# A change to a kernel

A Trainium2 kernel in Tile. Each change is traced through the code before it is run; then its result is given, and at the end why.

## The inputs

From the reference program:

~~~python
D_MODEL = 1024
BATCH = 1
SEQ = 512
DEPTH = 1
HEAD_DIM = 64
N_FOX_HEADS = 8
N_NSA_HEADS = 8
N_NSA_KV = 2
NSA_GROUP = N_NSA_HEADS // N_NSA_KV
FOX_WIDTH = N_FOX_HEADS * HEAD_DIM
NSA_WIDTH = N_NSA_HEADS * HEAD_DIM
MIX_WIDTH = FOX_WIDTH + NSA_WIDTH
KV_WIDTH = N_NSA_KV * HEAD_DIM
CMP_LEN = 32
CMP_STRIDE = 16
CMP_HIDDEN = 256
SEL_LEN = 64
SEL_TOPK = 16
WINDOW = 512
Q_BLOCK = 128
SEL_Q_BLOCK = 64
D_FF = 4 * D_MODEL
ROPE_THETA = 10000.0
EPS = 1e-6
NEG = -1e30
FORCE_BONUS = 1e4
IN_SIZES = [FOX_WIDTH, FOX_WIDTH, FOX_WIDTH, N_FOX_HEADS,
            NSA_WIDTH,
            KV_WIDTH, KV_WIDTH,
            KV_WIDTH, KV_WIDTH,
            KV_WIDTH, KV_WIDTH,
            3 * N_NSA_HEADS]
N_IN = sum(IN_SIZES)
kernel_name = "hymba_fox_nsa_hybrid_layer"
_drawn_inputs = setup_inputs
def setup_inputs(seed: int = 0) -> dict:
    key = jax.random.key(seed)
    ks = jax.random.split(key, 24)
    nrm = lambda k, shape, fan: jax.random.normal(k, shape, jnp.float32) * (fan ** -0.5)
    gain = lambda k, shape: 1.0 + 0.02 * jax.random.normal(k, shape, jnp.float32)
    small = lambda k, shape: 0.01 * jax.random.normal(k, shape, jnp.float32)
    L = DEPTH
    return {
        "x": jax.random.normal(ks[0], (BATCH, SEQ, D_MODEL), jnp.float32),
        "g_attn": gain(ks[1], (L, D_MODEL)),
        "w_in": nrm(ks[2], (L, D_MODEL, N_IN), D_MODEL),
        "b_f": jax.random.uniform(ks[3], (L, N_FOX_HEADS), jnp.float32, 1.0, 5.0),
        "b_gate": small(ks[4], (L, 3 * N_NSA_HEADS)),
        "cmpk_pe": 0.1 * jax.random.normal(ks[5], (L, CMP_LEN, HEAD_DIM), jnp.float32),
        "cmpk_w1": nrm(ks[6], (L, CMP_LEN * HEAD_DIM, CMP_HIDDEN), CMP_LEN * HEAD_DIM),
        "cmpk_b1": small(ks[7], (L, CMP_HIDDEN)),
        "cmpk_w2": nrm(ks[8], (L, CMP_HIDDEN, HEAD_DIM), CMP_HIDDEN),
        "cmpk_b2": small(ks[9], (L, HEAD_DIM)),
        "cmpv_pe": 0.1 * jax.random.normal(ks[10], (L, CMP_LEN, HEAD_DIM), jnp.float32),
        "cmpv_w1": nrm(ks[11], (L, CMP_LEN * HEAD_DIM, CMP_HIDDEN), CMP_LEN * HEAD_DIM),
        "cmpv_b1": small(ks[12], (L, CMP_HIDDEN)),
        "cmpv_w2": nrm(ks[13], (L, CMP_HIDDEN, HEAD_DIM), CMP_HIDDEN),
        "cmpv_b2": small(ks[14], (L, HEAD_DIM)),
        "g_fox": gain(ks[15], (L, FOX_WIDTH)),
        "g_nsa": gain(ks[16], (L, NSA_WIDTH)),
        "w_out": nrm(ks[17], (L, MIX_WIDTH, D_MODEL), MIX_WIDTH),
        "g_mlp": gain(ks[18], (L, D_MODEL)),
        "w_up": nrm(ks[19], (L, D_MODEL, D_FF), D_MODEL),
        "w_down": nrm(ks[20], (L, D_FF, D_MODEL), D_FF),
        "g_final": gain(ks[21], (D_MODEL,)),
    }
def setup_inputs(seed=0):
    import zlib
    import numpy as np
    out = dict(_drawn_inputs(seed))
    spreads = {}
    factors = {'b_gate': 22.968,
     'cmpk_pe': 4.236,
     'cmpk_b1': 29.959,
     'cmpk_b2': 22.641,
     'cmpv_b1': 7.964,
     'cmpv_b2': 4.281,
     'g_fox': 70.728,
     'g_nsa': 72.661,
     'g_mlp': 14.045,
     'g_final': 21.904}
    for name, (base, spread) in spreads.items():
        noise = np.random.default_rng([zlib.crc32(name.encode()), seed]).standard_normal(out[name].shape)
        drawn = base * np.exp(spread * noise) if base else spread * noise
        out[name] = __import__('jax').numpy.asarray(drawn.astype(out[name].dtype))
    for name, factor in factors.items():
        out[name] = (out[name] * factor).astype(out[name].dtype)
    return out
~~~

## The kernel

This version passes the check below. Parts that the changes do not touch are left out, as marked.

~~~python
import math
from collections import deque
from contextlib import ExitStack
import numpy as np
import concourse.bass as bass
import concourse.tile as tile
from concourse import mybir
F32 = mybir.dt.float32
F32R = mybir.dt.float32r
AF = mybir.ActivationFunctionType
ALU = mybir.AluOpType
P = 128
D = 1024
S = 512
NT = 4
NK = 8
DH = 64
NSTK = 20
NWARM = 10
AHEAD = 14
CMP = {1: ((0, 0),), 2: ((0, 1),), 8: ((1, 0),), 9: ((1, 1),)}
FILL = [3, 3, 2, 4, 4, 4, 4, 3, 3, 2] + [4] * 15
ON_POOL = {11, 14, 17, 19, 20} | set(range(22, 32))
BIG = 1e30
EPS = 1e-6
GELU_C = math.sqrt(2.0 / math.pi)
C_GA, C_GM, C_GF, C_GN, C_BFG, C_PEK, C_PEV, C_SEL = 0, 8, 16, 20, 24, 25, 41, 57
C_ID = 72
C_MASK = C_ID + 128
C_MC = C_MASK + 512
C_CQ = C_MC + 128
C_CK = C_CQ + 512
C_CC = C_CK + 512
C_B1 = C_CC + 128
C_B2 = C_B1 + 512
C_W2 = C_B2 + 128
C_END = C_W2 + 256
def hybrid_layer(tc, x, xT, wp, wfg, cst, gfin, out):
    nc = tc.nc
    uid = [0]
    def nm(s):
        uid[0] += 1
        return f"{s}_{uid[0]}"
    def f32(ap):
        return ap.bitcast(F32)
    stacks = {}
    def open_pool(name, side, **kw):
        stacks[name] = ExitStack()
        return stacks[name].enter_context(tc.tile_pool(name=name, bufs=1, side=side, reuse_waits="tile", **kw))
    def close_pool(*names):
        for n in names:
            stacks.pop(n).close()
# ... lines 53 to 57 left out
    nc.scalar.preload_act_table_set("natural_log_exp_and_others")
    cp = open_pool("cp", "left")
    pp = open_pool("pp", "left")
    xp = open_pool("xs", "left")
    rp = open_pool("ringA", "right")
    fvp = open_pool("foxv", "right")
    atp = open_pool("att", "right")
    psum = ExitStack()
    psp = psum.enter_context(tc.tile_pool(name="psp", bufs=1, space=bass.MemoryType.PSUM))
    n_banks = {"S": 3, "T": 2, "O": 2, "acc": 1}
    def stk(n, dt=F32R):
        return pp.tile([P, S], dt, tag="stk", name=nm(n), bufs=NSTK)
    def big(n, dt=F32R):
        return xp.tile([P, 8, S], dt, tag="big", name=nm(n), bufs=2)
    def t6(n, shape, dt=F32):
        return atp.tile(shape, dt, tag="t6", name=nm(n), bufs=4)
    def t8(n, dt=F32R):
        return atp.tile([P, 4, S], dt, tag="t8", name=nm(n), bufs=2)
    def w2k(n, dt=F32):
        return atp.tile([P, S], dt, tag="w2", name=nm(n), bufs=4)
    def sp3(n, dt=F32):
        return atp.tile([P, S], dt, tag="sp3", name=nm(n), bufs=2)
    def bank(tag):
        return psp.tile([P, 512], F32, tag=tag, name=nm(tag), bufs=n_banks[tag])
    def sub(eng, o, a, b):
        eng.tensor_tensor(o, a, b, op=ALU.subtract)
    next_piece = [0]
    class Ring:
        def __init__(self, pool, nh, nr, parts):
            self.pool, self.nh, self.nr, self.parts = pool, nh, nr, parts
            self.raws, self.queue, self.defer, self.auto = deque(), deque(), None, 0
        def fetch(self, between=None):
            i = next_piece[0]
            next_piece[0] += 1
            raw = self.pool.tile([P, 1024], F32, tag="wr", name=nm("wr"), bufs=self.nr)
            self.raws.append((i, raw))
            for k in range(2 if between else 1):
                c = slice(512 * k, 512 * k + 512) if between else slice(0, 1024)
                nc.sync.dma_start(raw[:, c], wp[i, :, c])
                if between:
                    between(k)
        def split(self):
            if not self.raws:
                self.fetch()
            i, raw = self.raws[0]
            if not self.queue or len(self.queue[-1][0]) == self.parts:
                self.queue.append(([], []))
            w = self.queue[-1]
            n = 1024 // self.parts
            c = slice(n * len(w[0]), n * len(w[0]) + n)
            hi = self.pool.tile([P, n], F32R, tag="wh", name=nm("wh"), bufs=self.nh * self.parts)
            lo = self.pool.tile([P, n], F32R, tag="wl", name=nm("wl"), bufs=self.nh * self.parts)
            w[0].append(hi)
            w[1].append(lo)
            last = len(w[0]) == self.parts
            def low():
                sub(nc.gpsimd if i in ON_POOL else nc.vector, lo, raw[:, c], f32(hi))
                if last and self.auto:
                    self.fetch()
            high = lambda: nc.scalar.activation(hi, raw[:, c], AF.Copy)
            if self.defer is None:
                high()
                low()
            else:
                self.defer.append((high, low))
            if last:
                self.raws.popleft()
        def ahead(self, n=1):
            for _ in range(n * self.parts):
                self.split()
        def piece(self):
            if not self.queue:
                self.ahead()
            return self.queue.popleft()
    ring = Ring(rp, 3, 2, 2)
    def part(w, a, n):
        k, c = divmod(a, 1024 // len(w[0]))
        return w[0][k][:, c:c + n], w[1][k][:, c:c + n]
    def mm3(ps, lh, ll, rh, rl, first, last):
        nc.tensor.matmul(ps, lh, rh, start=first, stop=False)
        nc.tensor.matmul(ps, ll, rh, start=False, stop=False)
        nc.tensor.matmul(ps, lh, rl, start=False, stop=last)
    def rsqrt(ss, scale, n, rname):
        v = cp.tile([P, n], F32, tag=f"rv{n}", name=nm("rv"), bufs=2)
        r = cp.tile([P, n], F32, tag=rname, name=nm(rname))
        t = cp.tile([P, n], F32, tag=f"rt{n}", name=nm("rt"), bufs=2)
        nc.vector.tensor_scalar(v, ss, scale, EPS, op0=ALU.mult, op1=ALU.add)
        nc.scalar.activation(t, v, AF.Ln)
        nc.scalar.activation(r, t, AF.Exp, scale=-0.5)
        nc.vector.tensor_mul(t, r, r)
        nc.vector.tensor_mul(t, t, v)
        nc.vector.tensor_scalar(t, t, -0.5, 1.5, op0=ALU.mult, op1=ALU.add)
        nc.vector.tensor_mul(r, r, t)
        return r
    warm = w2k("warm")[:, 0:P]
    nc.gpsimd.memset(warm, 0.0)
    ps = bank("acc")
    for _ in range(NWARM):
        nc.tensor.matmul(ps[:, 0:P], warm, warm, start=True, stop=True)
    c1 = cp.tile([P, C_ID], F32, name="c1")
    nc.scalar.dma_start(c1, cst[:, 0:C_ID])
    ga, gm = c1[:, C_GA:C_GA + 8], c1[:, C_GM:C_GM + 8]
    gf, gn = c1[:, C_GF:C_GF + 4], c1[:, C_GN:C_GN + 4]
    bfg = c1[0:32, C_BFG:C_BFG + 1]
    pek, pev = c1[:, C_PEK:C_PEK + 16], c1[:, C_PEV:C_PEV + 16]
    xh, xl = big("xh"), big("xl")
    def load_x(k0, n):
        raw = t6("xr", [P, 2, S])
        nc.sync.dma_start(raw[:, 0:n, :], xT[:, k0:k0 + n, :])
        for k in range(n):
            kt = k0 + k
            nc.scalar.activation(xh[:, kt, :], raw[:, k, :], AF.Copy, scale=ga[:, kt:kt + 1])
            nc.vector.scalar_tensor_tensor(xl[:, kt, :], raw[:, k, :], ga[:, kt:kt + 1], f32(xh[:, kt, :]),
                                           op0=ALU.mult, op1=ALU.subtract)
    def natural_piece(banks, w, m, ks=(0, 1)):
        for k in ks:
            kt = 2 * m + k
            for tb in range(NT):
                tok = slice(tb * P, tb * P + P)
                mm3(banks[tb], xh[:, kt, tok], xl[:, kt, tok], *part(w, k * 512, 512), kt == 0, kt == 7)
    def trans_unit(ps, w, kts=range(NK)):
        for kt in kts:
            mm3(ps, *part(w, kt * P, P), xh[:, kt, :], xl[:, kt, :], kt == 0, kt == 7)
    def rope(outt, ps, tab, tb, nh, dup=False):
        w = nh * 64
        v = ps[:, 0:w].rearrange("p (h d) -> p h d", d=64)
        t1 = w2k("rt1")[:, 0:w].rearrange("p (h d) -> p h d", d=64)
        t2 = sp3("rt2")[:, 0:w].rearrange("p (h d) -> p h d", d=64)
        nc.vector.tensor_tensor(t1, v, tab[:, tb, 0, :].unsqueeze(1).to_broadcast([P, nh, 64]), op=ALU.mult)
        for a in range(2):
            o = slice(32 * a, 32 * a + 32)
            i = slice(32 - 32 * a, 64 - 32 * a)
            nc.vector.tensor_tensor(t2[:, :, o], v[:, :, i], tab[:, tb, 1, o].unsqueeze(1).to_broadcast([P, nh, 32]),
                                    op=ALU.mult)
        if dup:
            t1, t2 = [t.unsqueeze(2).to_broadcast([P, nh, 2, 64]) for t in (t1, t2)]
        nc.gpsimd.tensor_tensor(outt, t1, t2, op=ALU.add)
    def q_stack(A, B, src, eng=None):
        nc.scalar.activation(A[0:64, :], src[0:64, :], AF.Copy)
        nc.scalar.activation(B[64:128, :], src[64:128, :], AF.Copy)
        sub(eng or nc.vector, A[64:128, :], src[0:64, :], f32(A[0:64, :]))
        sub(eng or nc.vector, B[0:64, :], src[64:128, :], f32(B[64:128, :]))
    def norm_row():
        ps = bank("T")
        for tb in range(NT):
            nc.tensor.transpose(ps[:, tb * P:tb * P + P], r1[:, tb:tb + 1].to_broadcast([P, P]), ident)
        nc.scalar.activation(rb, ps, AF.Copy)
    def cc(a, n):
        return c3[:, a - C_CC:a - C_CC + n]
    def q_trans(pr):
        ps = bank("T")
        for tb in range(NT):
            nc.tensor.transpose(ps[:, tb * P:tb * P + P], qn[:, tb, 2 * pr:2 * pr + 2, :].rearrange("p h d -> p (h d)"), ident)
        q_stack(QS[2 * pr], QS[2 * pr + 1], ps)
    def cmp_in(which):
        pe = (pek, pev)[which]
        xf = t6("xf", [P, 16, 2, 32])
        t = XX[which]
        nc.gpsimd.memset(xf[:, :, :, 31:32], 0.0)
        for g in range(2):
            src = bass.AP(tensor=t.tensor, offset=t[:, g, 0:1].offset, ap=[list(t.ap[0]), [1, 16], [8, 31]])
            nc.vector.tensor_tensor(xf[:, :, g, 0:31], src, pe.unsqueeze(2).to_broadcast([P, 16, 31]), op=ALU.add)
        yield
        xv = xf.rearrange("p l g n -> p l (g n)")
        ch = t8("ch").rearrange("p k s -> p (k s)").rearrange("p (l c) -> p l c", l=16)
        CH.append(ch)
        nc.scalar.activation(ch[:, :, 0:64], xv, AF.Copy)
        sub(nc.vector, ch[:, :, 64:128], xv, f32(ch[:, :, 0:64]))
        yield
    cbank, cmps = {}, {}
    def cmp_first(p):
        which = p // 4
        if p % 4 == 0:
            cbank[which] = bank(("acc", "T")[which])
        ps = cbank[which][:, 0:256]
        w = ring.piece()
        for k in range(4):
            kt = 4 * (p % 4) + k
            wh, wl = part(w, 256 * k, 256)
            nc.tensor.matmul(ps, CH[which][:, kt, :], wh, start=kt == 0, stop=False)
            nc.tensor.matmul(ps, CH[which][:, kt, :], wl, start=False, stop=kt == 15)
    def cmp_bias(which):
        ps = cbank[which][:, 0:256]
        hs = hb[64 * which:64 * which + 64, :]
        t = w2k("hl")[0:64, 0:256]
        nc.scalar.activation(t, ps[64:128, :], AF.Copy)
        nc.vector.tensor_tensor(t, ps[0:64, :], t, op=ALU.add)
        nc.vector.tensor_tensor(hs, t, cc(C_B1 + 256 * which, 256)[0:64, :], op=ALU.add)
    def cmp_hidden():
        pt = bank("S")
        for k in range(2):
            nc.tensor.transpose(pt[:, P * k:P * k + P], hb[:, P * k:P * k + P], ident)
        ptv = pt[:, 0:256].rearrange("p (k w j) -> p k w j", k=2, w=2)
        nc.scalar.activation(hh, ptv[:, :, 0, :], AF.Copy)
        nc.vector.tensor_sub(hl, ptv[:, :, 0, :], f32(hh))
        for k in range(2):
            v = ptv[:, k, 1, :].rearrange("p (g n) -> p g n", g=2).unsqueeze(2).to_broadcast([P, 2, 4, 32])
            nc.scalar.activation(vhh[:, k], v, AF.Copy)
            nc.vector.tensor_sub(vhl[:, k], v, f32(vhh[:, k]))
    def cmp_second():
        pk = bank("S")
        for k in range(2):
            mm3(pk[0:64, 0:64], hh[:, k, :], hl[:, k, :], w2h[:, k, :], w2l[:, k, :], k == 0, k == 1)
        for g in range(2):
            for k in range(2):
                mm3(pk[:, 64 + 64 * g:128 + 64 * g], vhh[:, k, g].rearrange("p h n -> p (h n)"),
                    vhl[:, k, g].rearrange("p h n -> p (h n)"), w2h[:, 2 + k, :], w2l[:, 2 + k, :], k == 0, k == 1)
        kt_ = w2k("kcn")
        kc, kr, k2 = [kt_[0:64, 64 * i:64 * i + 64] for i in range(3)]
        kd = kt_[0:64, 256:384].rearrange("p (a d) -> p a d", a=2)
        vf = kt_[:, 384:512].rearrange("p (g d) -> p g d", g=2)
        nc.vector.tensor_tensor(kc, pk[0:64, 0:64], cc(C_B2, 64)[0:64, :], op=ALU.add)
        nc.vector.tensor_tensor(vf, pk[:, 64:192].rearrange("p (g d) -> p g d", g=2),
                                cc(C_B2 + 64, 64).unsqueeze(1).to_broadcast([P, 2, 64]), op=ALU.add)
        tab = cc(C_CC, 128)[0:64, :]
        nc.vector.tensor_mul(kr, kc, tab[:, 0:64])
        nc.vector.tensor_mul(k2[:, 0:32], kc[:, 32:64], tab[:, 64:96])
        nc.vector.tensor_mul(k2[:, 32:64], kc[:, 0:32], tab[:, 96:128])
        nc.vector.tensor_tensor(kd, kr.unsqueeze(1).to_broadcast([64, 2, 64]), k2.unsqueeze(1).to_broadcast([64, 2, 64]), op=ALU.add)
        nc.scalar.activation(VC[:, :, 0:64], vf, AF.Copy)
        nc.vector.tensor_sub(VC[:, :, 64:128], vf, f32(VC[:, :, 0:64]))
        cmps["kd"] = kd
    def cmp_keys():
        pt2 = bank("S")
        nc.tensor.transpose(pt2[:, 0:64], cmps["kd"].rearrange("p a d -> p (a d)"), ident[0:64, 0:64])
        pv = pt2[:, 0:64].rearrange("p (g n) -> p g n", g=2)
        nc.scalar.activation(KC[:, :, 0:32], pv, AF.Copy)
        nc.vector.tensor_sub(KC[:, :, 32:64], pv, f32(KC[:, :, 0:32]))
    def k_trans(i):
        ps = bank("S")
        for tb in range(NT):
            nc.tensor.transpose(ps[:, tb * P:tb * P + P], kn[:, tb, i].rearrange("p a d -> p (a d)"), ident)
        nc.scalar.activation(KH[i], ps, AF.Copy)
        nc.vector.tensor_sub(KL[i], ps, f32(KH[i]))
    def fg_load():
        raw = w2k("fgr").rearrange("p (k c) -> p k c", k=NK)[:, :, 0:32]
        nc.sync.dma_start(raw, wfg)
        return raw
    def fg_weights(raw):
        fgw = w2k("fgw", F32R).rearrange("p (k c) -> p k c", k=NK)
        nc.scalar.activation(fgw[:, :, 0:32], raw, AF.Copy)
        nc.vector.tensor_sub(fgw[:, :, 32:64], raw, f32(fgw[:, :, 0:32]))
        return fgw
    zl = {}
    def fg_logits(fgw):
        ps = bank("acc")
        for kt in range(NK):
            nc.tensor.matmul(ps[0:64, :], fgw[:, kt, :], xh[:, kt, :], start=kt == 0, stop=False)
            nc.tensor.matmul(ps[0:64, :], fgw[:, kt, :], xl[:, kt, :], start=False, stop=kt == 7)
        zl[0], zl[1] = w2k("zl")[0:32, :], w2k("zfg")[0:32, :]
        nc.scalar.activation(zl[0], ps[32:64, :], AF.Copy)
        nc.vector.tensor_tensor(zl[0], ps[0:32, :], zl[0], op=ALU.add)
        nc.vector.tensor_tensor(zl[1], zl[0], rb[0:32, :], op=ALU.mult)
        nc.vector.tensor_scalar(zl[1], zl[1], bfg, None, op0=ALU.add)
        nc.scalar.activation(zl[0], zl[1], AF.Exp, scale=-1.0)
    def gate_trans():
        pg = bank("T")
        for tb in range(NT):
            nc.tensor.transpose(pg[:, tb * 32:tb * 32 + 32], zl[0][:, tb * P:tb * P + P], ident[0:32, 0:32])
        pgv = pg[:, 0:128].rearrange("p (t j) -> p t j", t=NT)
        nc.vector.tensor_scalar(gt, pgv[:, :, 8:32], 1e38, 1.0, op0=ALU.min, op1=ALU.add)
        nc.vector.reciprocal(gt, gt)
    def forget_sums():
        az, cf = w2k("az")[0:8, :], w2k("cf")[0:64, :]
        nc.gpsimd.memset(cf, 0.0)
        zf = zl[1][0:8, :]
        nc.vector.scalar_tensor_tensor(az, zf, -1.0, zf, op0=ALU.mult, op1=ALU.max)
        yield
        nc.scalar.activation(az, az, AF.Exp, scale=-1.0)
        nc.scalar.activation(az, az, AF.Ln, bias=1.0)
        yield
        nc.vector.scalar_tensor_tensor(az, zf, 0.0, az, op0=ALU.min, op1=ALU.subtract)
        nc.vector.tensor_tensor_scan(out=cf[0:8, :], data0=ones.to_broadcast([8, S]), data1=az, initial=0.0,
                                     op0=ALU.mult, op1=ALU.add)
        yield
        nc.scalar.activation(cs, cf, AF.Copy)
        yield
        nc.vector.tensor_sub(cs[32:40, :], cf[0:8, :], f32(cs[0:8, :]))
    def kv_out(tb):
        rope(kn[:, tb], kv_banks[tb], ck, tb, 4, dup=True)
        v = kv_banks[tb][:, 256:512].rearrange("p (h d) -> p h d", d=64)
        nc.scalar.activation(VN[:, tb, :, 0:64], v, AF.Copy, scale=r1[:, tb:tb + 1])
        nc.vector.scalar_tensor_tensor(VN[:, tb, :, 64:128], v, r1[:, tb:tb + 1], f32(VN[:, tb, :, 0:64]),
                                       op0=ALU.mult, op1=ALU.subtract)
    def vf_out(tb):
        v = vf_banks[tb].rearrange("p (h d) -> p h d", d=64)
        nc.scalar.activation(VF[:, tb, :, 0:64], v, AF.Copy, scale=r1[:, tb:tb + 1])
        nc.vector.scalar_tensor_tensor(VF[:, tb, :, 64:128], v, r1[:, tb:tb + 1], f32(VF[:, tb, :, 0:64]),
                                       op0=ALU.mult, op1=ALU.subtract)
    def unit_in(i, ps):
        t = stk("xx", F32).rearrange("p (g t) -> p g t", g=2)
        pv = ps.rearrange("p (t l) -> p l t", l=2)
        rv = rb.rearrange("p (t l) -> p l t", l=2)
        for g in range(2):
            for lp in range(2):
                src = slice(g * 64, g * 64 + 64)
                nc.vector.tensor_tensor(t[lp * 64:lp * 64 + 64, g, 0:256], pv[src, lp, :], rv[src, lp, :], op=ALU.mult)
        XX.append(t)
    def gelu():
        nc.vector.tensor_mul(hu, hb, hb)
        nc.vector.scalar_tensor_tensor(hu, hu, 1.0 / 0.044715, hb, op0=ALU.add, op1=ALU.mult)
        nc.scalar.activation(hu, hu, AF.Exp, scale=-2.0 * GELU_C * 0.044715)
        nc.vector.tensor_scalar(hu, hu, 1e38, 1.0, op0=ALU.min, op1=ALU.add)
        nc.vector.reciprocal(hu, hu)
        nc.vector.tensor_mul(hb, hb, hu)
    ones = cp.tile([8, 1], F32, name="ones")
    nc.gpsimd.memset(ones, 1.0)
    gt = cp.tile([P, NT, 24], F32, name="gt")
    cs = cp.tile([64, S], F32R, name="cs")
    KC = pp.tile([P, 2, 64], F32R, name="KC")
    VC = pp.tile([P, 2, P], F32R, name="VC")
    hh = pp.tile([P, 2, 64], F32R, name="hh")
    hl = pp.tile([P, 2, 64], F32R, name="hl")
    VN = pp.tile([P, NT, 4, P], F32R, name="VN")
    VF = fvp.tile([P, NT, 8, P], F32R, name="VF")
    c2 = cp.tile([P, C_CQ - C_ID], F32, name="c2")
    cq, ck = [stk(n, F32).rearrange("p (t a d) -> p t a d", t=NT, a=2) for n in ("cq", "ck")]
    F2 = [[pp.tile([P, S], F32R, name=f"f2{n}{p}") for n in "qk"] for p in range(2)]
    t = w2k("f2c")
    nc.gpsimd.memset(t, 0.0)
    for p in range(2):
        o = slice(64 - 64 * p, 128 - 64 * p)
        nc.gpsimd.tensor_copy(F2[p][1][o, :], t[o, :])
    for p in range(2):
        o = 64 - 64 * p
        nc.gpsimd.memset(t[o:o + 2, :], 1.0)
        nc.gpsimd.tensor_copy(F2[p][0][o:o + 64, :], t[o:o + 64, :])
    q_banks = [bank(t) for t in ("S", "S", "O", "O")]
    ring.fetch(between=lambda k: (ring.split(), load_x(k, 1)))
    xn = []
    for m in range(4):
        if m == 0:
            load_x(2, 2)
            ring.fetch()
        else:
            ring.ahead()
        if m < 2:
            load_x(2 * m + 4, 2)
        if m == 2:
            xn += [t6("xn", [P, D]) for tb in range(NT)]
            for tb in range(NT):
                nc.sync.dma_start(xn[tb], x[tb * P:tb * P + P, :])
            nc.sync.dma_start(c2, cst[:, C_ID:C_CQ])
            for i, t in enumerate((cq, ck)):
                nc.sync.dma_start(t.rearrange("p t a d -> p (t a d)"), cst[:, C_CQ + 512 * i:C_CQ + 512 * i + 512])
            fgr = fg_load()
        if m < 3:
            ring.fetch()
        natural_piece(q_banks, ring.piece(), m)
    ident, maskn = c2[:, 0:128], c2[:, 128:640]
    mc = c2[:, 640:768].rearrange("p (t n) -> p t n", t=NT)
    ring.auto = 1
    ssx = cp.tile([P, NT], F32, name="ssx")
    for tb in range(NT):
        nc.scalar.activation(xn[tb], xn[tb], AF.Square, accum_out=ssx[:, tb:tb + 1])
    ring.ahead()
    r1 = rsqrt(ssx, 1.0 / D, NT, "r1")
    rb = xp.tile([P, S], F32, name="rb")
    for t, eng in ((cq, nc.vector), (ck, nc.gpsimd)):
        v = t.rearrange("p t a d -> p t (a d)")
        eng.tensor_tensor(v, v, r1.unsqueeze(2).to_broadcast([P, NT, P]), op=ALU.mult)
    c3 = t6("c3", [P, C_END - C_CC])
    nc.sync.dma_start(c3, cst[:, C_CC:C_END])
    ring.ahead()
    fgw = fg_weights(fgr)
    qn = t8("qn", F32).rearrange("p t (h d) -> p t h d", d=64)
    QS = [stk("qs") for h in range(8)]
    hbu = stk("hbu", F32)
    hb, hu = hbu[:, 0:256], hbu[:, 256:512]
    w2hl = stk("w2hl").rearrange("p (a k d) -> p a k d", a=2, k=4)
    w2h, w2l = w2hl[:, 0], w2hl[:, 1]
    w2v = cc(C_W2, 256).rearrange("p (k d) -> p k d", k=4)
    XX, CH = [], []
    for tb in range(NT):
        rope(qn[:, tb], q_banks[tb], cq, tb, 8)
    ps = bank("acc")
    trans_unit(ps, ring.piece())
    norm_row()
    ring.ahead()
    unit_in(0, ps)
    for _ in cmp_in(0):
        pass
    ring.ahead()
    ps = bank("T")
    trans_unit(ps, ring.piece())
    unit_in(1, ps)
    ring.ahead()
    q_trans(0)
    fg_logits(fgw)
    q_trans(1)
    kv_banks = [bank(t) for t in ("S", "S", "O", "O")]
    sums = forget_sums()
    for m in range(4):
        w = ring.piece()
        natural_piece(kv_banks, w, m, (0,))
        ring.split()
        if m < 2:
            q_trans(2 + m)
        if m == 1:
            next(cin)
        natural_piece(kv_banks, w, m, (1,))
        ring.split()
        cmp_first(2 * m)
        ring.ahead()
        cmp_first(2 * m + 1)
        ring.ahead()
        if m == 0:
            cin = cmp_in(1)
            next(cin)
        if m % 2 == 1:
            cmp_bias(m // 2)
        if m == 1:
            gate_trans()
            nc.scalar.activation(w2h, w2v, AF.Copy)
            sub(nc.vector, w2l, w2v, f32(w2h))
        next(sums, None)
    kn = t8("kn", F32).rearrange("p t (h a d) -> p t h a d", a=2, d=64)
    vf_banks = [bank(t) for t in ("acc", "S", "T", "T")]
    vhh, vhl = [stk(n).rearrange("p (k g h n) -> p k g h n", k=2, g=2, h=4) for n in ("vhh", "vhl")]
    KH = [stk("kh") for i in range(4)]
    KL = [stk("kl") for i in range(4)]
    kv_out(0)
    kv_out(1)
    natural_piece(vf_banks, ring.piece(), 0)
    kv_out(2)
    kv_out(3)
    ring.ahead()
    gelu()
    natural_piece(vf_banks, ring.piece(), 1)
    next(sums, None)
    ring.ahead()
    w = ring.piece()
    natural_piece(vf_banks, w, 2, (0,))
    k_trans(0)
    natural_piece(vf_banks, w, 2, (1,))
    cmp_hidden()
    w = ring.piece()
    natural_piece(vf_banks, w, 3, (0,))
    k_trans(2)
    cmp_second()
    natural_piece(vf_banks, w, 3, (1,))
    cmp_keys()
    for tb in range(NT):
        vf_out(tb)
    def cmp_scores(g, qq):
# ... lines 503 to 506 left out
        if True:
            ps = bank("S")
            for a in range(2):
                qb = 2 * qq + a
                for h in range(4):
                    c = (a * 4 + h) * 64
                    nc.tensor.matmul(ps[:, c:c + 64], QS[4 * g + h][:, qb * P:qb * P + P], KC[:, g, :],
                                     start=True, stop=True)
            pv = ps.rearrange("p (a h j n) -> p a h j n", a=2, h=4, j=2)
            s = both[:, 256 * qq:256 * qq + 256].rearrange("p (a h n) -> p a h n", a=2, h=4)
            for a in range(2):
                nc.vector.tensor_tensor(s[:, a], pv[:, a, :, 0, :], mc[:, 2 * qq + a, :].unsqueeze(1).to_broadcast([P, 4, 32]), op=ALU.add)
                nc.vector.tensor_tensor(s[:, a], pv[:, a, :, 1, :], s[:, a], op=ALU.add)
            m = cp.tile([P, 8], F32, tag="cm", name=nm("cm"), bufs=2)
            sv = s.rearrange("p a h n -> p (a h) n")
            nc.vector.tensor_reduce(m, sv, axis=mybir.AxisListType.X, op=ALU.min)
            nc.vector.tensor_scalar(m, m, 1e20, None, op0=ALU.min)
            nc.vector.tensor_tensor(sv, sv, m.unsqueeze(2).to_broadcast([P, 8, 32]), op=ALU.subtract)
            nc.scalar.activation(s, s, AF.Exp, scale=-1.0)
            pc.append((s, sv, m))
    def cmp_norm(g, qq):
        s, sv, m = cmp_p[g][qq]
        if True:
            nc.vector.tensor_reduce(m, sv, axis=mybir.AxisListType.X, op=ALU.add)
            nc.vector.tensor_scalar(m, m, 0.5, None, op0=ALU.max)
            nc.vector.reciprocal(m, m)
            gv = gt[:, 2 * qq:2 * qq + 2, 12 * g:12 * g + 12].rearrange("p a (h c) -> p a h c", c=3)[:, :, :, 0]
            mv = m.rearrange("p (a h) -> p a h", a=2)
            nc.vector.tensor_tensor(mv, mv, gv, op=ALU.mult)
            nc.vector.tensor_tensor(sv, sv, m.unsqueeze(2).to_broadcast([P, 8, 32]), op=ALU.mult)
    def cmp_trans(pc):
        pt = bank("T")
        for qb in range(NT):
            nc.tensor.transpose(pt[:, qb * P:qb * P + P], pc[qb // 2][0][:, qb % 2].rearrange("p h n -> p (h n)"), ident)
        ch = stk("pch")
        cl = stk("pcl")
        nc.scalar.activation(ch, pt, AF.Copy)
        nc.vector.tensor_sub(cl, pt, f32(ch))
        return ch, cl
    cmp_p, cmp_t, o_bank = {}, {}, {}
    class Job:
        def __init__(self, q, kh, kl, v, bias, gate):
            self.q, self.q2, self.kh, self.kl, self.v, self.bias, self.gate = q, q, kh, kl, v, bias, gate
        def score(self, i):
            w = P * (i + 1)
            if i == 0:
                self.ps, self.p, self.st = [], [], []
            if i != 1:
                self.sb = bank("S")
            ps = self.sb[:, P:P + w] if i == 1 else self.sb[:, 0:w]
            qs = slice(i * P, i * P + P)
            nc.tensor.matmul(ps, self.q[:, qs], self.kh[:, 0:w], start=True, stop=False)
            nc.tensor.matmul(ps, self.q2[:, qs], self.kl[:, 0:w], start=False, stop=True)
            self.ps.append(ps)
        def soft(self, i):
            self.p.append(atp.tile([P, P * (i + 1)], F32, tag=f"sp{i}", name=nm("sp"), bufs=2))
            self.st.append(atp.tile([P, 3], F32, tag="st", name=nm("st"), bufs=16))
            m, den = self.st[i][:, 0:1], self.st[i][:, 1:2]
            nc.vector.tensor_tensor_reduce(out=self.p[i], in0=self.ps[i], in1=self.bias(i), scale=1.0, scalar=1e35,
                                           op0=ALU.add, op1=ALU.min, accum_out=m)
            nc.scalar.activation(self.p[i], self.p[i], AF.Exp, bias=m, scale=-1.0, accum_out=den)
        def norm(self, i):
            den, rs = self.st[i][:, 1:2], self.st[i][:, 2:3]
            nc.vector.reciprocal(rs, den)
            g = 1.0 if self.gate is None else self.gate(i)
            nc.gpsimd.tensor_scalar(self.p[i], self.p[i], rs, g, op0=ALU.mult, op1=ALU.mult)
        def trans(self, i):
            if i == 0:
                self.th = t6("pth", [P, 13 * P], F32R)
                self.tl = t6("ptl", [P, 13 * P], F32R)
                self.pt = []
            n = i + 1
            if i != 1:
                self.tb = bank("T")
            pt = self.tb[:, P:3 * P] if i == 1 else self.tb[:, 0:P * n]
            for j in range(n):
                nc.tensor.transpose(pt[:, j * P:j * P + P], self.p[i][:, j * P:j * P + P], ident)
            self.pt.append(pt.rearrange("p (n c) -> p n c", n=n))
        def blocks(self, t, i):
            if i == 0:
                return t[:, 0:P].unsqueeze(1)
            return bass.AP(tensor=t.tensor, offset=t[:, i * P:i * P + 1].offset,
                           ap=[list(t.ap[0]), [3 * P, i + 1], [1, P]])
        def hi(self, i):
            nc.scalar.activation(self.blocks(self.th, i), self.pt[i], AF.Copy)
        def lo(self, i):
            sub(nc.vector, self.blocks(self.tl, i), self.pt[i], self.blocks(f32(self.th[:, :]), i))
        def pv(self, o, part, first, last):
            t = (self.th, self.tl)[part]
            for j in range(NT):
                nc.tensor.matmul(o[:, j * P:S], self.v(j), t[:, 4 * j * P:(3 * j + NT) * P],
                                 start=first and part == 0 and j == 0, stop=last and part == 1 and j == NT - 1)
    class Out:
        def __init__(self, y, g):
            self.y, self.g, self.acc, self.t = y, g, None, {}
        def copy(self, h, o):
            self.t[h] = w2k("ot")[0:64, :]
            nc.scalar.activation(self.t[h], o[64:128, :], AF.Copy)
        def add(self, h, o):
            if h % 2 == 0:
                self.o = w2k("oo")
            r = slice(64 * (h % 2), 64 * (h % 2) + 64)
            nc.vector.tensor_tensor(self.o[r, :], o[0:64, :], self.t.pop(h), op=ALU.add)
        def pair(self, h):
            pr = h // 2
            g, o = self.g[:, pr:pr + 1], self.o
            t = w2k("sq")
            nc.scalar.activation(t, o, AF.Square)
            nc.scalar.activation(self.y[0][:, pr, :], self.o, AF.Copy, scale=g)
            def rest():
                if pr > 0:
                    (nc.vector if pr == 3 else nc.gpsimd).tensor_tensor(t, t, self.acc, op=ALU.add)
                nc.vector.scalar_tensor_tensor(self.y[1][:, pr, :], o, g, f32(self.y[0][:, pr, :]),
                                               op0=ALU.mult, op1=ALU.subtract)
                self.acc = t
            return rest
        def head(self, h, o):
            self.copy(h, o)
            self.add(h, o)
            if h % 2 == 1:
                self.pair(h)()
        def r(self, rname):
            ps = bank("T")
            for tb in range(NT):
                nc.tensor.matmul(ps[:, 2 * tb:2 * tb + 2], self.acc[:, tb * P:tb * P + P], onesc, start=True, stop=True)
            return rsqrt(ps[:, 0:8].rearrange("p (t a) -> p t a", a=2)[:, :, 0], 1.0 / 512, NT, rname)
    onesc = cp.tile([P, 2], F32, name="onesc")
    nc.gpsimd.memset(onesc, 1.0)
    nsa = Out([t8("yTn", F32R) for _ in range(2)], gn)
    TQ, TK = {}, {}
    later = []
    def pair_unit(i):
        w = ring.piece()
        ps = bank("acc")
        for kt in range(NK):
            trans_unit(ps, w, (kt,))
            if kt == 1 or (kt == 5 and i == 7):
                ring.ahead()
            if kt == NK - 1:
                pr = i // 2
                if i % 2:
                    TK[pr] = stk("tk", F32)
                    nc.vector.tensor_tensor(TK[pr], ps, rb, op=ALU.mult)
                else:
                    t, hi = stk("tq"), stk("tqh")
                    TQ[pr] = hi, t
                    nc.vector.scalar_tensor_tensor(f32(t), ps, -0.125, rb, op0=ALU.mult, op1=ALU.mult)
                    later.append((lambda: nc.scalar.activation(hi, f32(t), AF.Copy),
                                  lambda: sub(nc.vector, t, f32(t), f32(hi))))
            yield
    nbias = [maskn[:, 384 - P * i:512] for i in range(NT)]
    jobs = []
    for h in range(8):
        for br in range(2):
            kv = 2 * br + h // 4
            def gate(i, h=h, br=br):
                return gt[:, i, 3 * h + 1 + br:3 * h + 2 + br]
            jobs.append(Job(QS[h], KH[kv], KL[kv], lambda j, kv=kv: VN[:, j, kv, :],
                            lambda i: nbias[i], gate))
    fst, fc = {}, {}
    class FoxJob(Job):
        def __init__(self, h):
            self.h, self.gate, self.bias = h, None, lambda i: nbias[i]
            self.v = lambda j: VF[:, j, h, :]
        def prep(self):
            r, o = slice(0, 64), slice(64, 128)
            if self.h % 2:
                r, o = o, r
            hi, lo = TQ[self.h // 2]
            tk = TK[self.h // 2]
            self.q, self.kh = stk("fq"), stk("fk")
            self.q2, self.kl = F2[self.h % 2]
            nc.sync.dma_start(f32(self.q[r, :]), f32(hi[r, :]))
            nc.sync.dma_start(f32(self.q[o, :]), f32(lo[r, :]))
            nc.sync.dma_start(f32(self.q2[r, :]), f32(hi[r, :]))
            def keys():
                nc.sync.dma_start(f32(self.kh[o, :]), f32(self.kh[r, :]))
                sub(nc.gpsimd, self.kl[r, :], tk[r, :], f32(self.kh[r, :]))
            later.append((lambda: nc.scalar.activation(self.kh[r, :], tk[r, :], AF.Copy), keys))
# ... lines 686 to 688 left out
    def wout_unit(ps, y, w, kts, tok, half):
        for kt in kts:
            mm3(ps, y[0][:, kt, tok], y[1][:, kt, tok], *part(w[kt // 2], 512 * (kt % 2), 512), kt == 0, kt == 3)
    def tokens(tb):
        return slice(tb * P, tb * P + P)
    NJ = 16
# ... lines 695 to 697 left out
        for tb in range(NT):
# ... lines 699 to 712 left out
    def all_units():
        for i in range(8):
            yield from pair_unit(i)
        yield from nsa_units()
    units = all_units()
    def fill(n=1):
        for _ in range(int(n)):
            next(units, None)
    heads = []
    def finish(h):
        g = h // 4
        r = slice(32 * (h % 4), 32 * (h % 4) + 32)
        for k in range(2):
            nc.tensor.matmul(o_bank[h], VC[r, g, :], cmp_t[g][k][r, :], start=False, stop=k == 1,
                             tile_position=(32 * (h % 4), 0))
        heads.append((nsa, h, o_bank[h]))
# ... lines 729 to 743 left out
    ring.defer = later
# ... lines 745 to 751 left out
        last = jobs[s - 2] if s > 1 else None
# ... lines 753 to 827 left out
    ring.defer, ring.auto = None, 0
# ... lines 829 to 841 left out
    h1 = hp.tile([P, NT, D], F32, name="h1")
    ssh = cp.tile([P, NT, 2], F32, name="ssh")
    up = open_pool("up", "right")
    uh = up.tile([P, NK, S], F32R, name="uh")
    ul = up.tile([P, NK, S], F32R, name="ul")
    def wout_evac(ps, tb, half):
        cols = slice(512 * half, 512 * half + 512)
        nc.vector.scalar_tensor_tensor(h1[:, tb, cols], ps, rf[:, tb:tb + 1], fc["xr"][:, tb, cols], op0=ALU.mult, op1=ALU.add)
        jk = up.tile([P, S], F32, tag="jk", name=nm("jk"), bufs=2)
        nc.scalar.activation(jk, h1[:, tb, cols], AF.Square, accum_out=ssh[:, tb, half:half + 1])
    def mlp_in(kt):
        ps = bank("T")
        for tb in range(NT):
            nc.tensor.transpose(ps[:, tb * P:tb * P + P], h1[:, tb, kt * P:kt * P + P], ident)
        nc.scalar.activation(uh[:, kt, :], ps, AF.Copy, scale=gm[:, kt:kt + 1])
        nc.vector.scalar_tensor_tensor(ul[:, kt, :], ps, gm[:, kt:kt + 1], f32(uh[:, kt, :]),
                                       op0=ALU.mult, op1=ALU.subtract)
    def up_mm(ps, w, kts):
        for kt in kts:
            mm3(ps, *part(w, kt * P, P), uh[:, kt, :], ul[:, kt, :], kt == 0, kt == 7)
    for tb in range(NT):
        wout_unit(banks[tb], fox.y, wf, (3,), tokens(tb), 0)
    wf = [ring.piece() for _ in range(2)]
    for tb in range(NT):
        ps = bank("OOTS"[tb])
# ... lines 867 to 880 left out
        ps = bank(t)
# ... lines 882 to 890 left out
    def mlp_piece():
        return (ring if next_piece[0] % 9 < 3 else ring2).piece()
    ssum = cp.tile([P, NT], F32, name="ssum")
    nc.vector.tensor_tensor(ssum, ssh[:, :, 0], ssh[:, :, 1], op=ALU.add)
    r2 = rsqrt(ssum, 1.0 / D, NT, "r2")
    r2s = cp.tile([P, NT], F32, name="r2s")
    nc.vector.tensor_mul(r2s, r2, r2)
    gfb = mp.tile([P, D], F32, name="gfb")
    nc.sync.dma_start(gfb, gfin.to_broadcast([P, D]))
    sso = cp.tile([P, NT, 2], F32, name="sso")
    ss1 = cp.tile([P, NT], F32, name="ss1")
    tags = ["S", "O", "T", "S", "acc", "O", "S", "T"]
    un = [0]
    def nbank():
        un[0] += 1
        return bank(tags[un[0] % 8])
    for e in range(8):
        ah = mp.tile([P, 4, S], F32R, tag="ah", name=nm("ah"), bufs=2)
        al = mp.tile([P, 4, S], F32R, tag="al", name=nm("al"), bufs=2)
        for f in range(4):
# ... lines 911 to 916 left out
            t = mp.tile([P, S], F32, tag="mt", name=nm("mt"), bufs=2)
            a = mp.tile([P, S], F32, tag="ma", name=nm("ma"), bufs=2)
# ... lines 919 to 923 left out
        for tb in range(NT):
# ... lines 925 to 930 left out
            for half in range(2):
# ... lines 932 to 935 left out
                if e == 7:
                    jo = mp.tile([P, S], F32, tag="mt", name=nm("jo"), bufs=2)
                    nc.scalar.activation(jo, h1[:, tb, cols], AF.Square, accum_out=sso[:, tb, half:half + 1])
            if e == 7:
                nc.vector.tensor_tensor(ss1[:, tb:tb + 1], sso[:, tb, 0:1], sso[:, tb, 1:2], op=ALU.add)
                r3 = rsqrt(ss1[:, tb:tb + 1], 1.0 / D, 1, f"r3{tb}")
                for half in range(2):
                    cols = slice(512 * half, 512 * half + 512)
                    ob = mp.tile([P, S], F32, tag="ob", name=nm("ob"), bufs=4)
# ... lines 945 to 953 left out
    def kmajor(w):
        n = w.shape[1]
        k = 1024 // n
        return [w[m * k * P:(m + 1) * k * P].reshape(k, P, n).transpose(1, 0, 2).reshape(P, k * n)
                for m in range(w.shape[0] // (k * P))]
    kv = np.concatenate([cols["ks"], cols["kw"], cols["vs"], cols["vw"]], 1)
    ps = kmajor(cols["qn"]) + kmajor(cols["kc"]) + kmajor(cols["vc"])
# ... lines 961 to 995 left out
    def tab(pos):
        ang = pos.astype(np.float32)[:, None] * inv[None, :]
        co, si = np.cos(ang), np.sin(ang)
        return np.concatenate([co, co, -si, si], 1).astype(np.float32)
# ... lines 1000 to 1014 left out
def _arrays(i):
    x = np.ascontiguousarray(i["x"][0])
    wp, wfg = _pieces(i["w_in"][0], i["cmpk_w1"][0], i["cmpv_w1"][0], i["w_out"][0], i["w_up"][0], i["w_down"][0])
    return {
        "x_d": x,
        "xT_d": np.ascontiguousarray(x.T.reshape(NK, P, S).transpose(1, 0, 2)),
        "wp_d": wp,
        "wfg_d": wfg,
        "cst_d": _consts(i),
        "gfin_d": np.ascontiguousarray(i["g_final"].reshape(1, D)),
    }
def kernel(**inputs):
    import concourse.bacc as bacc
    from concourse.bass_utils import run_bass_kernel_spmd
    arrays = _arrays({k: np.asarray(v) for k, v in inputs.items()})
    nc = bacc.Bacc("TRN2", target_bir_lowering=False, num_devices=1)
    args = [nc.dram_tensor(k, a.shape, F32, kind="ExternalInput").ap() for k, a in arrays.items()]
    o = nc.dram_tensor("out_d", (S, D), F32, kind="ExternalOutput").ap()
    with tile.TileContext(nc) as tc:
        hybrid_layer(tc, *args, o)
    r = run_bass_kernel_spmd(nc, [arrays], core_ids=[0])
    return r.results[0]["out_d"].reshape(1, S, D)
~~~

## The check

Each version is built for the chip and then run in the instruction-level simulator with its race detector on. The run must end, and the outputs must be finite and agree with the reference within bounds. A version can fail by a data race, a semaphore race, a deadlock, NaN or inf, wrong values, a read of memory that it has not written, or a refusal by the build. The simulator fills memory that was never written with NaN and refuses most reads of bytes that still belong to an earlier tile. Tile gives a tile its slot at its first write; tiles of one tag take their slots in the order in which the code first writes them, while other ready work may be reordered; a deadlock over slots is found when the kernel is built. The race detector takes semaphore waits and drains, with what follows from them, as order. Queue order serves between TensorE's matmuls and transposes, except in the row-tile case below; on another engine it does not order a compute instruction's write after an earlier compute instruction's read, whatever the distance. It also counts as data races, when nothing orders them, two engines on one PSUM bank and 32-partition quadrant, reads included; two matmuls from different row tiles of one tiling mode into one bank and quadrant; and two Pool instructions in which different Q7 cores both read or both write the same 16 partitions, the cores being counted from each operand's start partition. A wait on an engine's compute instruction covers its earlier compute instructions. Most reads of SBUF or PSUM bytes last written under another tensor's name are refused, padding included.

## Change 1, to the kernel above

~~~diff
--- before.py
+++ after.py
@@ -85,11 +85,14 @@
     class Ring:
         def __init__(self, pool, nh, nr, parts):
             self.pool, self.nh, self.nr, self.parts = pool, nh, nr, parts
-            self.raws, self.queue, self.defer, self.auto = deque(), deque(), None, 0
+            self.raws, self.queue, self.defer, self.auto, self.more = deque(), deque(), None, 0, None
         def fetch(self, between=None):
             i = next_piece[0]
             next_piece[0] += 1
-            raw = self.pool.tile([P, 1024], F32, tag="wr", name=nm("wr"), bufs=self.nr)
+            if self.more and i % 2:
+                raw = self.more()
+            else:
+                raw = self.pool.tile([P, 1024], F32, tag="wr", name=nm("wr"), bufs=self.nr)
             self.raws.append((i, raw))
             for k in range(2 if between else 1):
                 c = slice(512 * k, 512 * k + 512) if between else slice(0, 1024)
@@ -161,14 +164,23 @@
     bfg = c1[0:32, C_BFG:C_BFG + 1]
     pek, pev = c1[:, C_PEK:C_PEK + 16], c1[:, C_PEV:C_PEV + 16]
     xh, xl = big("xh"), big("xl")
+    raws = {}
     def load_x(k0, n):
-        raw = t6("xr", [P, 2, S])
-        nc.sync.dma_start(raw[:, 0:n, :], xT[:, k0:k0 + n, :])
+        if k0 % 2 == 0:
+            raws[k0 // 2] = t6("xr", [P, 2, S])
+        raw = raws[k0 // 2][:, k0 % 2:k0 % 2 + n, :]
+        nc.sync.dma_start(raw, xT[:, k0:k0 + n, :])
         for k in range(n):
             kt = k0 + k
             nc.scalar.activation(xh[:, kt, :], raw[:, k, :], AF.Copy, scale=ga[:, kt:kt + 1])
             nc.vector.scalar_tensor_tensor(xl[:, kt, :], raw[:, k, :], ga[:, kt:kt + 1], f32(xh[:, kt, :]),
                                            op0=ALU.mult, op1=ALU.subtract)
+    def square_x(i):
+        r = raws[i]
+        nc.scalar.activation(r, r, AF.Square)
+        for k in range(2):
+            if i or k:
+                nc.gpsimd.tensor_tensor(raws[0][:, 0, :], raws[0][:, 0, :], r[:, k, :], op=ALU.add)
     def natural_piece(banks, w, m, ks=(0, 1)):
         for k in ks:
             kt = 2 * m + k
@@ -203,7 +215,7 @@
             nc.tensor.transpose(ps[:, tb * P:tb * P + P], r1[:, tb:tb + 1].to_broadcast([P, P]), ident)
         nc.scalar.activation(rb, ps, AF.Copy)
     def cc(a, n):
-        return c3[:, a - C_CC:a - C_CC + n]
+        return c3[a][:, 0:n]
     def q_trans(pr):
         ps = bank("T")
         for tb in range(NT):
@@ -268,7 +280,7 @@
         vf = kt_[:, 384:512].rearrange("p (g d) -> p g d", g=2)
         nc.vector.tensor_tensor(kc, pk[0:64, 0:64], cc(C_B2, 64)[0:64, :], op=ALU.add)
         nc.vector.tensor_tensor(vf, pk[:, 64:192].rearrange("p (g d) -> p g d", g=2),
-                                cc(C_B2 + 64, 64).unsqueeze(1).to_broadcast([P, 2, 64]), op=ALU.add)
+                                cc(C_B2, 128)[:, 64:128].unsqueeze(1).to_broadcast([P, 2, 64]), op=ALU.add)
         tab = cc(C_CC, 128)[0:64, :]
         nc.vector.tensor_mul(kr, kc, tab[:, 0:64])
         nc.vector.tensor_mul(k2[:, 0:32], kc[:, 32:64], tab[:, 64:96])
@@ -360,6 +372,8 @@
         nc.vector.tensor_scalar(hu, hu, 1e38, 1.0, op0=ALU.min, op1=ALU.add)
         nc.vector.reciprocal(hu, hu)
         nc.vector.tensor_mul(hb, hb, hu)
+    onesc = cp.tile([P, 2], F32, name="onesc")
+    nc.gpsimd.memset(onesc, 1.0)
     ones = cp.tile([8, 1], F32, name="ones")
     nc.gpsimd.memset(ones, 1.0)
     gt = cp.tile([P, NT, 24], F32, name="gt")
@@ -372,19 +386,8 @@
     VF = fvp.tile([P, NT, 8, P], F32R, name="VF")
     c2 = cp.tile([P, C_CQ - C_ID], F32, name="c2")
     cq, ck = [stk(n, F32).rearrange("p (t a d) -> p t a d", t=NT, a=2) for n in ("cq", "ck")]
-    F2 = [[pp.tile([P, S], F32R, name=f"f2{n}{p}") for n in "qk"] for p in range(2)]
-    t = w2k("f2c")
-    nc.gpsimd.memset(t, 0.0)
-    for p in range(2):
-        o = slice(64 - 64 * p, 128 - 64 * p)
-        nc.gpsimd.tensor_copy(F2[p][1][o, :], t[o, :])
-    for p in range(2):
-        o = 64 - 64 * p
-        nc.gpsimd.memset(t[o:o + 2, :], 1.0)
-        nc.gpsimd.tensor_copy(F2[p][0][o:o + 64, :], t[o:o + 64, :])
     q_banks = [bank(t) for t in ("S", "S", "O", "O")]
     ring.fetch(between=lambda k: (ring.split(), load_x(k, 1)))
-    xn = []
     for m in range(4):
         if m == 0:
             load_x(2, 2)
@@ -393,10 +396,8 @@
             ring.ahead()
         if m < 2:
             load_x(2 * m + 4, 2)
-        if m == 2:
-            xn += [t6("xn", [P, D]) for tb in range(NT)]
-            for tb in range(NT):
-                nc.sync.dma_start(xn[tb], x[tb * P:tb * P + P, :])
+        square_x(m)
+        if m == 0:
             nc.sync.dma_start(c2, cst[:, C_ID:C_CQ])
             for i, t in enumerate((cq, ck)):
                 nc.sync.dma_start(t.rearrange("p t a d -> p (t a d)"), cst[:, C_CQ + 512 * i:C_CQ + 512 * i + 512])
@@ -404,20 +405,26 @@
         if m < 3:
             ring.fetch()
         natural_piece(q_banks, ring.piece(), m)
+        if m == 2:
+            ps = bank("acc")
+            for tb in range(NT):
+                nc.tensor.matmul(ps[:, 2 * tb:2 * tb + 2], raws[0][:, 0, tb * P:tb * P + P], onesc, start=True, stop=True)
+            r1 = rsqrt(ps[:, 0:8].rearrange("p (t a) -> p t a", a=2)[:, :, 0], 1.0 / D, NT, "r1")
     ident, maskn = c2[:, 0:128], c2[:, 128:640]
     mc = c2[:, 640:768].rearrange("p (t n) -> p t n", t=NT)
     ring.auto = 1
-    ssx = cp.tile([P, NT], F32, name="ssx")
-    for tb in range(NT):
-        nc.scalar.activation(xn[tb], xn[tb], AF.Square, accum_out=ssx[:, tb:tb + 1])
+    ring.more = lambda: t6("wx", [P, 1024])
+    ring.fetch()
+    ring.fetch()
     ring.ahead()
-    r1 = rsqrt(ssx, 1.0 / D, NT, "r1")
     rb = xp.tile([P, S], F32, name="rb")
     for t, eng in ((cq, nc.vector), (ck, nc.gpsimd)):
         v = t.rearrange("p t a d -> p t (a d)")
         eng.tensor_tensor(v, v, r1.unsqueeze(2).to_broadcast([P, NT, P]), op=ALU.mult)
-    c3 = t6("c3", [P, C_END - C_CC])
-    nc.sync.dma_start(c3, cst[:, C_CC:C_END])
+    c3 = {}
+    for c, n, i in ((C_CC, 128, 0), (C_B2, 128, 0), (C_W2, 256, 1), (C_B1, 256, 1), (C_B1 + 256, 256, 2)):
+        c3[c] = atp.tile([P, P * (i + 1)], F32, tag=f"sp{i}", name=nm("c3"), bufs=2)
+        nc.sync.dma_start(c3[c][:, 0:n], cst[:, c:c + n])
     ring.ahead()
     fgw = fg_weights(fgr)
     qn = t8("qn", F32).rearrange("p t (h d) -> p t h d", d=64)
@@ -445,6 +452,16 @@
     q_trans(0)
     fg_logits(fgw)
     q_trans(1)
+    F2 = [[pp.tile([P, S], F32R, name=f"f2{n}{p}") for n in "qk"] for p in range(2)]
+    t = w2k("f2c")
+    nc.gpsimd.memset(t, 0.0)
+    for p in range(2):
+        o = slice(64 - 64 * p, 128 - 64 * p)
+        nc.gpsimd.tensor_copy(F2[p][1][o, :], t[o, :])
+    for p in range(2):
+        o = 64 - 64 * p
+        nc.gpsimd.memset(t[o:o + 2, :], 1.0)
+        nc.gpsimd.tensor_copy(F2[p][0][o:o + 64, :], t[o:o + 64, :])
     kv_banks = [bank(t) for t in ("S", "S", "O", "O")]
     sums = forget_sums()
     for m in range(4):
@@ -458,14 +475,16 @@
         natural_piece(kv_banks, w, m, (1,))
         ring.split()
         cmp_first(2 * m)
-        ring.ahead()
+        if m < 3:
+            ring.ahead()
         cmp_first(2 * m + 1)
-        ring.ahead()
+        if m % 2 == 1:
+            cmp_bias(m // 2)
+        if m < 3:
+            ring.ahead()
         if m == 0:
             cin = cmp_in(1)
             next(cin)
-        if m % 2 == 1:
-            cmp_bias(m // 2)
         if m == 1:
             gate_trans()
             nc.scalar.activation(w2h, w2v, AF.Copy)
@@ -476,13 +495,16 @@
     vhh, vhl = [stk(n).rearrange("p (k g h n) -> p k g h n", k=2, g=2, h=4) for n in ("vhh", "vhl")]
     KH = [stk("kh") for i in range(4)]
     KL = [stk("kl") for i in range(4)]
+    ring.ahead()
     kv_out(0)
     kv_out(1)
     natural_piece(vf_banks, ring.piece(), 0)
+    ring.ahead()
     kv_out(2)
     kv_out(3)
     ring.ahead()
     gelu()
+    ring.more = None
     natural_piece(vf_banks, ring.piece(), 1)
     next(sums, None)
     ring.ahead()
@@ -630,8 +652,6 @@
             for tb in range(NT):
                 nc.tensor.matmul(ps[:, 2 * tb:2 * tb + 2], self.acc[:, tb * P:tb * P + P], onesc, start=True, stop=True)
             return rsqrt(ps[:, 0:8].rearrange("p (t a) -> p t a", a=2)[:, :, 0], 1.0 / 512, NT, rname)
-    onesc = cp.tile([P, 2], F32, name="onesc")
-    nc.gpsimd.memset(onesc, 1.0)
     nsa = Out([t8("yTn", F32R) for _ in range(2)], gn)
     TQ, TK = {}, {}
     later = []
~~~

### Trace

**Step 1. Inventory, in diff order.**
- `Ring.__init__`/`fetch`: with `self.more` set, odd pieces land in a tile from `more()` (tag `t6`) and even ones in `wr`.
- `load_x`: one `[P, 2, S]` tile per pair of k tiles, kept in `raws`. New `square_x(i)` squares a tile in place on ScalarE and adds its halves into `raws[0][:, 0, :]` on Pool.
- `cc`: indexes a dict `c3` by start column; one caller is rewritten.
- `onesc` moves up; the `F2` block moves down, after `q_trans(1)`.
- Load loop: the `xn` loads go, `square_x(m)` enters, and the constant loads move from m=2 to m=0. At m=2 a matmul into bank `acc` and `rsqrt` make `r1`.
- After the loop: `ssx` goes, `ring.more` is set, two extra fetches follow, and `c3` becomes five tiles in tags `sp0`, `sp1`, `sp2`.
- kv loop: two `ahead()` calls are skipped at m=3 and re-added later; `cmp_bias` moves up; `more = None` after `gelu()`.

**Step 2. Are odd and even halves of `raws[0]` both written?** `load_x(0,1)` makes the tile and fills half 0. `load_x(1,1)` gives `1 % 2 = 1`, reuses `raws[0]` and fills half 1. `load_x(2,2)`, `load_x(4,2)`, `load_x(6,2)` make `raws[1..3]`. That is four tiles in four `t6` slots, all kept. The squares overwrite data that `xh` and `xl` read earlier in the code. Those are tracked accesses to one tile, so semaphores order the writes after the reads.

**Step 3. What does `r1` sum?** The intended quantity is the sum over all 1024 features, since the scale is `1.0 / D` with D=1024. By trips:
- m=0: `load_x(2,2)`, `load_x(4,2)`, then `square_x(0)`. With i=0, k=0 is skipped and k=1 adds half 1 into half 0. The accumulator holds k tiles 0 and 1.
- m=1: `load_x(6,2)`, then `square_x(1)` adds tiles 2 and 3.
- m=2: `square_x(2)` adds tiles 4 and 5. Then `natural_piece`, then `if m == 2:` runs the matmuls on `raws[0][:, 0, ...]` and `r1 = rsqrt(...)`.
- m=3: `square_x(3)` adds tiles 6 and 7, after the matmuls in code order.

Can reordering put `square_x(3)` first? Its Pool add writes `raws[0][:, 0, :]`, which the m=2 matmuls read. That is a write after a read, so the tracked dependency makes the add wait for the matmuls. The matmuls therefore always see six of eight tiles, 768 features. Nothing later recomputes `r1`; the `ssx` sums and the second `rsqrt` were removed.

**Step 4. How far off are the results?** Inputs `x` are unit normal, so the sum is about 768 and the mean about 0.75. `r1` comes out near 1.155 instead of 1. It varies per token as well, because two tiles are missing.
- `cq` and `ck` are multiplied by `r1`, so NSA scores grow by about 1.33.
- `rb`, made by `norm_row` from `r1`, scales the FoX queries and keys, again about 1.33.
- `zl[1]`, the forget and gate logits, grows by 1.155 before the bias is added, and compression inputs use `rb` too.

The value scale through `VN` and `VF` partly cancels in the later output norm. The softmax sharpness, gates and forget sums do not cancel. With `g_fox` and `g_nsa` scaled about 70 times, the mixer outputs are not lost beneath the residual. The values stay finite: `EPS` and the positive sum keep Ln valid.

**Step 5. Does the extra prefetch stall at build?** Fetches up to the loop's end are i=0 to 4, with 0 to 3 split. The extra fetches are 5 (`t6`) and 6 (`wr`, with 4 as neighbour), so `wr` holds 4 and 6, its two slots. Each later split of n fetches n+3. A `wx` takes a `t6` slot freed by squares or by an earlier split; at most two `wx` and one `xf` are live among four. After `more = None`, piece 26 waits for the slot of 24. The split of 24 needs no bytes of 26, so that is delay and not a cycle in the printed lines. How the unprinted part drains the ring is left out.

**Step 6. Does piece order hold in the kv loop?** Before it the queue holds 6, 7, 8, the full three pieces of `wh`/`wl`. m=0 consumes 6, 7, 8 and splits 9, 10, 11. At m=3, pieces 15, 16, 17 are consumed and only 18 is split. Then `ahead` gives 19, piece 18 is used, two aheads give 20 and 21, and 19 is used. At most three pieces are held, so the moved calls balance.

**Step 7. Are the `c3` tiles read inside what was written?** Keys used are `C_CC`, `C_B2`, `C_W2`, `C_B1` and `C_B1 + 256`; all five exist. The `sp2` tile is 384 columns wide and filled to 256, and `cc(..., 256)` reads 256. The bias for V is `cc(C_B2, 128)[:, 64:128]`, inside 128. Each tag holds at most two of them against `bufs=2`.

**Step 8. `w2` slots with the moved `f2c` and `cmp_bias`.** At m=1 `zl`, `zfg`, `az` and `cf` are live, and `hl` waits for `zl`, whose last reader is `gate_trans`. That transpose needs a `T` bank and `ident`, neither of which depends on `hl`. `f2c` is released by its Pool copies before `az` needs a slot. No cycle arises.

**Step 9. The new accumulator path on each engine.** Pool touches only SBUF here. The matmuls write columns 0 to 7 of `acc`, each with `start=True`, and VectorE reads only columns 0, 2, 4 and 6 of them. The Trainium skill's PSUM page says a start clears the bits and not the data over the bank, so four separate single-matmul groups keep their results. `onesc` is filled by its memset before use.

**Step 10. Weighing.** The slots, constants and bank accesses close on the printed lines, apart from the ring's unprinted tail. The missing `raws[3]` in the norm of step 3 is certain on every schedule, because the dependency itself fixes the order. The forecast is that the run ends with finite outputs that disagree with the reference.

Verdict before the run: it gives wrong values (chance of passing: 3 in 100).

### Result

The version deadlocked.

~~~text
DeadlockException: Deadlock detected!
Tile wr_546_2500 (needed by I-2501, InstDMACopy from kernel.py::99) is waiting for a slot of tag 'wr' of pool 'ringA' (bufs=2); all of that tag's slots are held by wr_456_2119, wr_502_2312.
If the tiles on a line above must be live at the same time, raise bufs= for their tag or give some of them another tag.
  line 1053, in kernel: with tile.TileContext(nc) as tc:
~~~

## Trying a fix

`wr_546` is a third unsplit even-or-odd piece in tag `wr`: its DMA, I-2501, needs a slot while `wr_456` and `wr_502` hold both. The two added `ring.fetch()` calls keep three raws pending, since every split of n then fetches n+3. That fits while odd pieces use `t6`. After `ring.more = None` every fetch takes `wr`, so n+3 waits for the later split of n+1. Step 5 called this mere delay. A blocked fetch also stands before the sync DMAs of `FoxJob.prep`, whose scores and softmax likely precede the work that lets n+1 split. This repair shrinks the lead to the old single raw once `t6` is given up; skipping two automatic fetches there also restores the piece count for the tail. Separately, step 3's early `r1` can be mended by moving its block to m=3.

~~~diff
--- before.py
+++ after.py
@@ -116,5 +116,7 @@
             def low():
                 sub(nc.gpsimd if i in ON_POOL else nc.vector, lo, raw[:, c], f32(hi))
-                if last and self.auto:
+                if last and self.auto > 1:
+                    self.auto -= 1
+                elif last and self.auto:
                     self.fetch()
             high = lambda: nc.scalar.activation(hi, raw[:, c], AF.Copy)
@@ -406,5 +408,5 @@
             ring.fetch()
         natural_piece(q_banks, ring.piece(), m)
-        if m == 2:
+        if m == 3:
             ps = bank("acc")
             for tb in range(NT):
@@ -506,4 +508,5 @@
     gelu()
     ring.more = None
+    ring.auto = 3
     natural_piece(vf_banks, ring.piece(), 1)
     next(sums, None)
~~~

Splits 22 and 23 now fetch nothing, so only piece 24 is pending; the split of 24 fetches 25, as in the kernel before the change. No later fetch waits for a future split, and `next_piece` agrees with the old tail. At m=3 the matmuls see all eight squared tiles. The remaining risks are a deadlock over `t6` or `w2` slots that the first message hid, and a left-out line that depends on the ring's state. A pass is likely. Chance of passing: 82 in 100.

The patched version passed the check.

The run confirms that the patched version builds and agrees with the reference; it was not run on a chip. It cures the fault by skipping two fetches, so the deeper prefetch ends with `ring.more`. The `m == 3` hunk was not tested alone. "n+3 waits for the later split of n+1" is false for n=22: 23 sits in `t6`, so 25 takes the slot of 22. The `prep` link partly guesses at left-out lines: the message shows which slots are held, but the printed lines do not show how the wait closes into a cycle.

## Why change 1 failed

The build's rule decides: `wr` has two slots (`Ring(rp, 3, 2, 2)`), and the last reader of the slot that a fetch needs must not itself wait for anything held up behind that fetch. Before the change one raw was outstanding after each split, so a fetch reused a slot already read in code order. The second fault has its own rule: a tracked write after a read keeps `square_x(3)` behind matmuls written before it.

On a chip. The build stops while the instructions are being ordered, so no program exists and nothing reaches a chip.

The trace in hindsight. Step 5 went wrong. It counted rightly that "piece 26 waits for the slot of 24", then closed with "that is delay and not a cycle" because split 24 needs no bytes of 26. That tested data dependence alone. It did not ask what stands behind the blocked `nc.sync.dma_start(raw[:, c], wp[i, :, c])`, nor note that the deficit recurs at later splits, three pieces against `bufs=self.nr` of two.

Steps 3 and 4 found a separate defect in `r1`. The patched version removes it by forming `r1` at m=3. Its wrong values were never run, since the build stopped first. Step 10 ranked that defect above the wait, although a deadlock found while building comes earlier. Its statement that the slots close and its forecast that the run ends were false, because both rested on the delay of step 5.

To carry over. When a prefetch ring loses a second tag in mid-run, recount the pieces outstanding against the remaining `bufs`. A fetch written before the last reader of the slot it needs must be followed through its whole queue before it is called a mere delay.
